# A change to a kernel

A Trainium2 kernel in raw Bass. Each change is traced through the code before it is run; then its result is given, and at the end why.

## The inputs

From the reference program:

~~~python
D_MODEL = 1024
BATCH = 1
SEQ = 2048
DEPTH = 1
CHUNK = 128
A_GROUPS = 8
A_GROUP_DIM = D_MODEL // A_GROUPS
A_WIDTH = A_GROUPS * A_GROUP_DIM
B_HEADS = 8
B_HEAD_DIM = D_MODEL // B_HEADS
B_WIDTH = B_HEADS * B_HEAD_DIM
Q_BLOCK = 128
EPS = 1e-6
IN_WIDTHS = (A_WIDTH, A_WIDTH, A_WIDTH, B_WIDTH, B_WIDTH, B_WIDTH, B_WIDTH, D_MODEL, D_MODEL)
IN_PROJ_WIDTH = sum(IN_WIDTHS)
SPLIT_POINTS = tuple(int(p) for p in np.cumsum(IN_WIDTHS)[:-1])
kernel_name = "hybrid_gmlp_stickbreaking_gated_block"
_drawn_inputs = setup_inputs
def setup_inputs(seed: int = 0) -> dict:
    key = jax.random.key(seed)
    ks = jax.random.split(key, 11)
    f32 = jnp.float32
    x = jax.random.normal(ks[0], (BATCH, SEQ, D_MODEL), f32)
    norm_in = 1.0 + 0.02 * jax.random.normal(ks[1], (DEPTH, D_MODEL), f32)
    w_in = jax.random.normal(ks[2], (DEPTH, D_MODEL, IN_PROJ_WIDTH), f32) * D_MODEL ** -0.5
    norm_v = 1.0 + 0.02 * jax.random.normal(ks[3], (DEPTH, A_WIDTH), f32)
    w_s = jax.random.normal(ks[4], (DEPTH, A_GROUPS, CHUNK, CHUNK), f32) * (0.5 * CHUNK ** -0.5)
    b_s = 1.0 + 0.02 * jax.random.normal(ks[5], (DEPTH, A_GROUPS, CHUNK), f32)
    w_o_gmlp = jax.random.normal(ks[6], (DEPTH, A_WIDTH, D_MODEL), f32) * A_WIDTH ** -0.5
    w_o_sb = jax.random.normal(ks[7], (DEPTH, B_WIDTH, D_MODEL), f32) * B_WIDTH ** -0.5
    w_out = jax.random.normal(ks[8], (DEPTH, D_MODEL, D_MODEL), f32) * D_MODEL ** -0.5
    norm_final = 1.0 + 0.02 * jax.random.normal(ks[9], (D_MODEL,), f32)
    return {"x": x, "norm_in": norm_in, "w_in": w_in, "norm_v": norm_v, "w_s": w_s,
            "b_s": b_s, "w_o_gmlp": w_o_gmlp, "w_o_sb": w_o_sb, "w_out": w_out,
            "norm_final": norm_final}
def setup_inputs(seed=0):
    import zlib
    import numpy as np
    out = dict(_drawn_inputs(seed))
    spreads = {}
    factors = {'norm_in': 5.694, 'norm_v': 8.0, 'b_s': 8.0, 'norm_final': 2.849}
    for name, (base, spread) in spreads.items():
        noise = np.random.default_rng([zlib.crc32(name.encode()), seed]).standard_normal(out[name].shape)
        drawn = base * np.exp(spread * noise) if base else spread * noise
        out[name] = __import__('jax').numpy.asarray(drawn.astype(out[name].dtype))
    for name, factor in factors.items():
        out[name] = (out[name] * factor).astype(out[name].dtype)
    return out
~~~

## The kernel

This version passes the check below. Parts that the changes do not touch are left out, as marked.

~~~python
from contextlib import ExitStack
import concourse.bass as bass
from concourse import mybir
from concourse.alu_op_type import AluOpType as ALU
ACT = mybir.ActivationFunctionType
F32 = mybir.dt.float32
F32R = mybir.dt.float32r
P = 128
D = 1024
S = 2048
KT = D // P
NT = S // P
CW = 512
NC = S // CW
HEADS = 8
GROUPS = 8
EPS = 1e-6
# ... lines 18 to 26 left out
    def sb(self, name, shape, dt=F32):
        return self.memory.enter_context(self.nc.sbuf_tensor(f"{self.prefix}_{name}", shape, dt))
    def ps(self, name, shape):
        return self.memory.enter_context(self.nc.psum_tensor(f"{self.prefix}_{name}", shape, F32))
    def sem(self, name):
        self.used.append(self.nc.alloc_semaphore(name=f"{self.prefix}_{name}"))
        return self.used[-1]
# ... lines 34 to 49 left out
P1, P6, P2, P7, P5, P4, P3 = range(7)
GROUP = S // 2
HALF_K = KT // 2
PRODUCTS_7 = 7
def norm_and_project(nc, x, norm_in, w_in, norm_v, w_s, b_s, w_o_gmlp, w, s, carried):
# ... lines 55 to 76 left out
    TILES = GROUP // P
# ... lines 78 to 88 left out
    with ExitStack() as memory:
        sc = Scope(nc, memory, "in")
# ... lines 91 to 96 left out
        x_sb = sc.sb("x_sb", [P, 2, D])
        ident = carried.ident
        gain = sc.sb("gain", [P, KT])
        sq_sum = sc.sb("sq_sum", [P, TILES, 2])
        mean_sq = sc.sb("mean_sq", [P, TILES])
        inv_rms = sc.sb("inv_rms", [P, TILES])
        minus_half = sc.sb("minus_half", [P, 1])
# ... lines 104 to 108 left out
        p1, u3, o11, o22 = (o[:, i] for i in range(4))
        u2 = carried.last
# ... lines 111 to 117 left out
        unread = a_lo[:, P3, 0:2].rearrange("p k c -> p (k c)")
        bank_a, bank_b, bank_c = ([banks[3 * b + j] for b in range(2)] for j in range(3))
# ... lines 120 to 146 left out
        right = [{P1: h11, P6: h11, P2: h21, P7: h12, P5: h12, P4: h21, P3: h22},
                 {P1: h11, P6: x_all, P2: h21, P7: h12, P5: h11, P4: h21, P3: h22}]
# ... lines 149 to 158 left out
        squared, mean_done, rms_done, scaled, turned, h_done = (
            sc.sem(n) for n in ("squared", "mean_done", "rms_done", "scaled", "turned", "h_done"))
# ... lines 161 to 165 left out
        prod = sc.sems("prod", PRODUCTS_7)
        p1_done, c11_done, u2_done, u3_done, c22_done, c21_done, c12_done = (
            sc.sem(n) for n in ("p1_done", "c11_done", "u2_done", "u3_done", "c22_done", "c21_done", "c12_done"))
# ... lines 169 to 177 left out
        mixed, gained, biased, y_done = (sc.sem(n) for n in ("mixed", "gained", "biased", "y_done"))
# ... lines 179 to 223 left out
        def _(sp):
# ... lines 225 to 293 left out
            def store_wide_12(w_):
                done = (wide_summed, wide_sum_done(w_, P3, 3)) if w_ % 2 else (gelu_done, gelu_of(w_, P3, 3))
# ... lines 296 to 347 left out
            def load_for_attention():
# ... lines 349 to 360 left out
                for i in range(ZBS):
                    rows, cols = result(i)
# ... lines 363 to 365 left out
                for i in range(2):
                    rows, cols = block_a(i)
# ... lines 368 to 444 left out
        def _(pool):
            def rms(u):
                b = u % TILES
                pool.wait_ge(mean_done, u + 1)
                pool.tensor_tensor(inv_rms[:, b:b + 1], mean_sq[:, b:b + 1], minus_half[:, :],
                                   ALU.pow).then_inc(rms_done, 1)
# ... lines 451 to 490 left out
            def add_bias(t, half):
                cols = halves_v[half]
# ... lines 493 to 547 left out
        def _(act):
            def squares(u):
                b, load = x_place(u)
                act.wait_ge(x_loaded[b], 16 * (load + 1))
                act.wait_ge(h_done, 2 * u)
                if u == TILES:
                    act.wait_ge(wide_summed, wide_sum_done(len(by_token) - 1, P4, HALF_K - 1))
                for half in range(2):
                    if half:
                        act.wait_ge(squared, 2 * (u - TILES) + 1)
                    act.activation(bank_t[:, :], x_bufs[b][:, half * CW:(half + 1) * CW], ACT.Square,
                                   scale=float(D) ** -0.5, accum_out=sq_sum[:, u % TILES, half:half + 1])\
                        .then_inc(squared, 1)
# ... lines 561 to 566 left out
            def scale(u):
# ... lines 568 to 601 left out
            def round_kt(n):
                g, in_group = divmod(n, TILES_G)
                product = n // HALF_K
# ... lines 605 to 785 left out
        def _(dve):
            def mean(u):
                b = u % TILES
                if u < TILES:
                    dve.wait_ge(first_squared, u + 1)
                    dve.tensor_scalar(mean_sq[:, b:b + 1], sq_sum[:, b, 0:1], 1.0, EPS, ALU.mult, ALU.add)\
                        .then_inc(mean_done, 1)
                    return
                dve.wait_ge(squared, 2 * (u - TILES) + 2)
                dve.tensor_scalar(mean_sq[:, b:b + 1], sq_sum[:, b, 0:1], sq_sum[:, b, 1:2], EPS, ALU.add, ALU.add)\
                    .then_inc(mean_done, 1)
            def scale(u):
# ... lines 798 to 816 left out
            def t3(j):
                cols = slice(j * P, (j + 1) * P)
# ... lines 819 to 821 left out
            def t2(j):
                cols = slice(j * P, (j + 1) * P)
# ... lines 824 to 940 left out
            def early_rest(i):
                hi, lo = halves_of(carried, w.items[i])
# ... lines 943 to 1136 left out
        def _(pe):
            def turn(u, half):
                b = x_place(u)[0] if isinstance(u, int) else LATER
                bank = turn_banks(u)[half] if isinstance(u, int) else bank_t
# ... lines 1141 to 1148 left out
                for k in range(HALF_K):
                    at = (half * HALF_K + k) * P
                    ins = pe.transpose(bank[:, k * P:(k + 1) * P], x_bufs[b][:, at:at + P], ident[:, :])
                ins.then_inc(turned, 1)
            def product(i, bank, g, n):
                pe.wait_ge(w_ready[i], n + 1)
                pe.wait_ge(a_ready[i], g + 1)
                opens = i in (P1, P6, P5, P4)
                for k in range(HALF_K):
                    hi, lo = w_hi[:, i, k], w_lo[:, i, k]
                    pe.matmul(bank[:, :], hi, a_hi[:, i, k], start=opens and k == 0, stop=False,
                              skip_group_check=True)
                    pe.matmul(bank[:, :], hi, a_lo[:, i, k], start=False, stop=False, skip_group_check=True)
                    mm = pe.matmul(bank[:, :], lo, a_hi[:, i, k], start=False, stop=k == HALF_K - 1,
                                   skip_group_check=True)
                mm.then_inc(prod[i], 1)
            def wait_wide_bank(w_, i, j):
                if i == P1 or i == P6:
# ... lines 1167 to 1170 left out
                    if i == P1:
                        sem, count = [(c11_done, FREE_2 + n6 + 1), (u3_done, FREE_2 + n6 + 1), (c12_done, FREE_2 + n6 + 1),
                                      (c11_done, FREE_2 + n7 + 1)][j]
                    else:
                        sem, count = [(u3_done, FREE_2 + n7 + 1), (c12_done, FREE_2 + n7 + 1), (c21_done, FREE_1 + n7 + 1),
                                      (h_done, 4 * TILES) if w_ else (f22_done, 1)][j]
                    pe.wait_ge(sem, count)
# ... lines 1178 to 1183 left out
            def wide_product(w_, i):
                opens = i in (P1, P6, P5, P4)
                for k in range(HALF_K):
                    n = TILES_K * w_ + HALF_K * i + k
                    hi, lo = kt_slot(w_hi, n), kt_slot(w_lo, n)
                    pe.wait_ge(kt_ready, n + 1)
                    for j in range(HALF_K):
                        bank, tokens = banks[j if i in (P1, P2, P5, P3) else HALF_K + j], slice(j * P, (j + 1) * P)
                        if k == 0:
                            wait_wide_bank(w_, i, j)
                        pe.matmul(bank[:, :], a_hi[:, i, k, tokens], hi, start=opens and k == 0, stop=False,
                                  skip_group_check=True)
                        pe.matmul(bank[:, :], a_hi[:, i, k, tokens], lo, start=False, stop=False, skip_group_check=True)
                        mm = pe.matmul(bank[:, :], a_lo[:, i, k, tokens], hi, start=False, stop=k == HALF_K - 1,
                                       skip_group_check=True)
                        if k == HALF_K - 1:
                            mm.then_inc(kt_used, 1)
                    if k < HALF_K - 1:
                        mm.then_inc(kt_used, 1)
# ... lines 1203 to 1206 left out
            def mix(t, half):
                if half:
                    pe.wait_ge(gained, 2 * t + 1)
                else:
                    wait_past(pe, gained, 2 * t)
# ... lines 1212 to 1214 left out
                for k in range(GROUPS // 2):
                    gs = slice((half * GROUPS // 2 + k) * P, (half * GROUPS // 2 + k + 1) * P)
                    mm = pe.matmul(bank_t[:, k * P:(k + 1) * P], va[t % 2][:, gs], w_scaled[:, gs], start=True, stop=True)
                mm.then_inc(mixed, 1)
            def turn_w(half):
# ... lines 1220 to 1224 left out
                for k in range(GROUPS // 2):
                    ins = pe.transpose(bank_t[:, k * P:(k + 1) * P], mask_in[:, half * GROUPS // 2 + k, :], ident[:, :])
                ins.then_inc(w_turned, 1)
# ... lines 1228 to 1232 left out
            def wait_bank(i, n):
                sem = {P1: c11_done, P6: u3_done, P5: c12_done, P4: c21_done}[i]
# ... lines 1235 to 1241 left out
            def pair(t, b, g, with_tile):
# ... lines 1243 to 1268 left out
                pe.wait_ge(c22_done, n + 1)
# ... lines 1270 to 1279 left out
            def plain_block(bank, i, a, opens, closes):
                for k in range(HALF_K):
                    hi, lo = w_hi[:, i, k], w_lo[:, i, k]
                    pe.matmul(bank[:, :], hi, a_hi[:, a, k], start=opens and k == 0, stop=False)
                    pe.matmul(bank[:, :], hi, a_lo[:, a, k], start=False, stop=False)
                    mm = pe.matmul(bank[:, :], lo, a_hi[:, a, k], start=False, stop=closes and k == HALF_K - 1)
                return mm
            def plain_11_21(bank, i, j):
# ... lines 1288 to 1292 left out
                plain_block(bank, j, P2, False, True).then_inc(plain, 1)
            def plain_12_22(bank, i, j):
                pe.wait_ge(a12_ready, 2)
                plain_block(bank, i, P4, True, False).then_inc(prod[i], 1)
                pe.wait_ge(a_ready[P3], 1)
                plain_block(bank, j, P3, False, True).then_inc(plain, 1)
            pe.wait_ge(ident_done, 1)
            for i in (P6, P7, P3, P2, P4):
                pe.sem_inc(prod[i], 1)
# ... lines 1302 to 1335 left out
PW = 2 * P
PT = PW // P
NPW = S // PW
QT = CW // P
# ... lines 1340 to 1342 left out
SLOTS = 10
# ... lines 1344 to 1351 left out
class Pieces:
# ... lines 1353 to 1395 left out
        for half in range(2):
# ... lines 1397 to 1455 left out
    def last_product(self, item):
        _, h, n = item
        return QT * self.units.index((h, n, n)) + QT - 1
# ... lines 1459 to 1478 left out
def halves_of(carried, item):
# ... lines 1480 to 1482 left out
    if which in "wo":
        rows, cols = slice(n * KT // 2, (n + 1) * KT // 2), slice(m % QT * P, (m % QT + 1) * P)
# ... lines 1485 to 1487 left out
def attention(nc, w_o_gmlp, w_o_sb, w, s, carried):
    BLOCKS = HEADS * QT
    with ExitStack() as memory:
        sc = Scope(nc, memory, "att")
# ... lines 1492 to 1508 left out
        turned, hi_copied, lo_copied, product = (sc.sem(n) for n in ("turned", "hi_copied", "lo_copied", "product"))
# ... lines 1510 to 1528 left out
        def queries(n):
            _, sup, _, r = w.pieces[n]
            return slice((QT * sup + r) * P, (QT * sup + r + 1) * P)
        @block.sync
        def _(sp):
# ... lines 1534 to 1545 left out
            def load_zb(i):
                rows, cols = result(i)
                sp.wait_ge(y_stored[i % ZBS], 16 * (i // ZBS))
                sp.dma_start(zb[i % ZBS], s["zb_T"][rows, cols]).then_inc(zb_loaded[i % ZBS], 16)
            def load_gate(i):
                rows, cols = block_a(i)
                sp.wait_ge(pa_stored[i % 2], 16 * (i // 2))
                sp.dma_start(gate[i % 2][:, :], s["ga_T"][rows, cols]).then_inc(gate_loaded[i % 2], 16)
            def store_result(i):
                rows, cols = result(i)
                sp.wait_ge(y_done, i + 1)
                sp.dma_start(s["yb_T"][rows, cols], zb[i % ZBS]).then_inc(y_stored[i % ZBS], 16)
                if ZBS <= i + 2 < HEADS * NSUP:
                    load_zb(i + 2)
            def store_block(i):
                rows, cols = block_a(i)
                sp.wait_ge(f_done, i + 1)
                sp.dma_start(s["pa_T"][rows, cols], gate[i % 2][:, :]).then_inc(pa_stored[i % 2], 16)
# ... lines 1564 to 1592 left out
        def _(pool):
            def rest_of_split(item):
                hi, lo = halves_of(carried, item)
                src, _, _ = raw_of(item)
                pool.wait_ge(split_hi, hi_of[item] + 1)
                pool.tensor_tensor(lo, src, hi.bitcast(F32), ALU.subtract).then_inc(split_done, 1)
            def weights(n):
# ... lines 1600 to 1608 left out
                pool.tensor_tensor(a, a, rest[r][:, left + 1:left + width + 1], ALU.mult).then_inc(weighted, 1)
# ... lines 1610 to 1615 left out
        def _(act):
            def split(item):
                which, m, n = item
                src, loaded, count = raw_of(item)
                act.wait_ge(loaded, count)
# ... lines 1621 to 1628 left out
                act.activation(halves_of(carried, item)[0], src, ACT.Copy).then_inc(split_hi, 1)
            def sigmoids(n):
# ... lines 1631 to 1638 left out
                act.activation(slot[n % SLOTS][:, 0:width], src, ACT.Sigmoid, scale=SCALE)
                act.activation(src, src, ACT.Sigmoid, scale=-SCALE).then_inc(rest_done, 1)
            def split_v(item):
                src, loaded, count = raw_of(item)
                act.wait_ge(loaded, count)
                if item[1]:
                    act.wait_ge(product, w.last_product(("v", item[1] - 1, item[2])) + 1)
                act.activation(halves_of(carried, item)[0], src, ACT.Copy).then_inc(v_hi_done, 1)
            def split_first_chunk(i):
                src, hi, _ = carried.first_chunk(i)
                act.wait_ge(carried.y_loaded, 16)
                act.wait_ge(z_full, len(w.pieces))
                act.activation(hi, src, ACT.Copy).then_inc(carried.y_hi_done, 1)
            def copy_weights(m):
                step, c0 = w.step_of["B", m], w.first_column(m)
                act.wait_ge(turned, step + 1)
                if m >= W_BUFS:
                    act.wait_ge(product, m - W_BUFS + 1)
                act.activation(wT_hi[m % W_BUFS][:, c0:], bank_of(step)[:, c0:], ACT.Copy).then_inc(hi_copied, 1)
# ... lines 1658 to 1669 left out
        def _(dve):
            def scan(n):
# ... lines 1672 to 1677 left out
                if n in w.diagonals:
                    ins = dve.tensor_tensor_scan(out=row[:, left + width - P:left + width][:, ::-1],
                                                 data0=z_ps[n % Z_BANKS][:, width - P:width][:, ::-1],
                                                 data1=not_older[:, ::-1], initial=row[:, left + width:left + width + 1],
                                                 op0=ALU.mult, op1=ALU.max)
                    if width == P:
                        ins.then_inc(scanned, 1)
                        return
                    ins.then_inc(scanned_first, 1)
                    dve.wait_ge(scanned_first, sum(w.width(m) > P for m in w.diagonals[:w.diagonals.index(n) + 1]))
                    width -= P
                dve.tensor_tensor_scan(out=row[:, left:left + width][:, ::-1],
                                       data0=z_ps[n % Z_BANKS][:, 0:width][:, ::-1],
                                       data1=row[:, S:S + 1].to_broadcast([P, width]),
                                       initial=row[:, left + width:left + width + 1], op0=ALU.mult,
                                       op1=ALU.bypass).then_inc(scanned, 1)
            def rest_of_v(item):
                hi, lo = halves_of(carried, item)
                src, _, _ = raw_of(item)
                dve.wait_ge(v_hi_done, w.v_of[item] + 1)
                dve.tensor_tensor(lo, src, hi.bitcast(F32), ALU.subtract).then_inc(v_lo_done, 1)
            def rest_of_first_chunk(i):
                src, hi, lo = carried.first_chunk(i)
                dve.wait_ge(carried.y_hi_done, i + 1)
                dve.tensor_tensor(lo, src, hi.bitcast(F32), ALU.subtract).then_inc(carried.y_lo_done, 1)
# ... lines 1703 to 1709 left out
            def gated_result(i):
                dve.wait_ge(product, w.turns.index((i // NSUP, NSUP - 1 - i % NSUP, 0, QT - 1)) + 1)
                dve.wait_ge(zb_loaded[i % ZBS], 16 * (i // ZBS + 1))
                dve.tensor_tensor(zb[i % ZBS], y_ps[:, :], zb[i % ZBS], ALU.mult).then_inc(y_done, 1)
            def gated_block(i):
                dve.wait_ge(f_read, KT * (i + 1))
                dve.wait_ge(gate_loaded[i % 2], 16 * (i // 2 + 1))
                dve.tensor_tensor(gate[i % 2][:, :], f_ps[:, :], gate[i % 2][:, :], ALU.mult).then_inc(f_done, 1)
# ... lines 1718 to 1732 left out
        def _(pe):
            def logits(n):
# ... lines 1735 to 1739 left out
                qs, ks = queries(n), slice(g * CW, g * CW + width)
# ... lines 1741 to 1747 left out
            def turn_weights(m):
# ... lines 1749 to 1752 left out
                for r in range(QT):
                    if QT * sup + r >= kt:
                        n = m // QT * QT + r
                        ins = pe.transpose(bank_of(step)[:, r * P:(r + 1) * P], slot[n % SLOTS][:, at:at + P],
                                           ident[:, :])
                ins.then_inc(turned, 1)
            def product_with_v(m):
                h, sup, g, kt = w.turns[m]
                c0, ks, b = w.first_column(m), slice(kt * P, (kt + 1) * P), m % W_BUFS
# ... lines 1762 to 1768 left out
                pe.matmul(y_ps[:, c0:], v_lo[:, ks], wT_hi[b][:, c0:], start=False, stop=last).then_inc(product, 1)
            def project_a(f):
# ... lines 1771 to 1774 left out
                cols = slice(r * P, (r + 1) * P)
                tokens, weights = ("a", h, j), ("w", h // NSUP * QT + r, j // (KT // 2))
                wait_split(pe, tokens, weights)
                pe.matmul(f_ps[:, :], wo_hi[:, j, cols], ya_hi[:, j], start=j == 0, stop=False)
                pe.matmul(f_ps[:, :], wo_hi[:, j, cols], ya_lo[:, j], start=False, stop=False)
                pe.matmul(f_ps[:, :], wo_lo[:, j, cols], ya_hi[:, j], start=False, stop=j == KT - 1).then_inc(f_read, 1)
# ... lines 1781 to 1789 left out
def chunk_cols(c):
    return slice(S - (c + 1) * CW, S - c * CW)
# ... lines 1792 to 1795 left out
def merge_and_project_out(nc, x, w_out, norm_final, out, s, carried):
    x_t = x.rearrange("a (t p) d -> (a t) p d", p=P)
    out_t = out.rearrange("a (t p) d -> (a t) p d", p=P)
# ... lines 1799 to 1801 left out
    CHUNKS = NSUP
    LAST_C, LAST_N = CHUNKS - 1, NPW - 1
    TILES_Y = CHUNKS * KT
    with ExitStack() as memory:
        sc = Scope(nc, memory, "b")
# ... lines 1807 to 1809 left out
        staged = [carried.buffer[0], sc.sb("staged", [P, S])[:, :]]
        sums = sc.sb("sums", [P, S])
        pieces = [staged[0], staged[1], sums[:, :], staged[0]]
        w_mid = [sc.sb(n, [P, 2, S], F32R) for n in ("w_hi", "w_lo")]
# ... lines 1814 to 1817 left out
        x_sb = [carried.as_tiles(n) for n in (2, 3)]
        p1, u2, u3 = carried.last, *(carried.buffer[4][:, i * CW:(i + 1) * CW] for i in range(2))
        gain = sc.sb("gain", [P, D])
        half_sum = sc.sb("half_sum", [P, 2, PT, 2])
        mean_sq, inv_rms = (sc.sb(n, [P, 2, PT]) for n in ("mean_sq", "inv_rms"))
        minus_half = sc.sb("minus_half", [P, 1])
        banks = [sc.ps(f"bank{i}", [P, CW]) for i in range(BANKS)]
        bank_a, bank_b, bank_c = ([banks[3 * b + j] for b in range(2)] for j in range(3))
        bank_d, unread = banks[6], banks[7]
        low, high = slice(0, HALF_K), slice(HALF_K, KT)
# ... lines 1828 to 1831 left out
        def y_half(half, n):
            c, j = divmod(n, KT)
            place = (LATER_PLACES if c else FIRST_PLACES)[j]
            return (carried.hi, carried.lo)[half][:, place // 4, place % 4 * CW:(place % 4 + 1) * CW]
        def wo(half, j, k):
            return (carried.wo if k < QT else carried.ya)[half][:, j, k % QT * P:(k % QT + 1) * P]
        def right(half, i):
            if i in (P6, P2):
                place = w_mid[half][:, i - P6]
            else:
                place = (carried.hi, carried.lo)[half][:, {P1: 4, P7: 5, P5: 2, P4: 0, P3: 1}[i]]
            return place.rearrange("p (k f) -> p k f", f=CW)
        def m_half(half, i):
            place, at = ((6, 0), (6, 1), (3, 0), (3, 1), (6, 2), (6, 3), (3, 2))[i]
            return (carried.hi, carried.lo)[half][:, place, at * CW:(at + 1) * CW].rearrange("p (k t) -> p k t", k=HALF_K)
# ... lines 1847 to 1849 left out
        row_done, full, gated, added = (sc.sem(n) for n in ("row_done", "full", "gated", "added"))
        m_stored = sc.sems("m_stored", KT)
        piece_loaded, t_done, t_stored = sc.sems("piece_loaded", HALF_K), sc.sem("t_done"), sc.sems("t_stored", HALF_K)
        raw_w_loaded, w_hi_done, w_lo_done = sc.sems("raw_w_loaded", 2), sc.sem("w_hi_done"), sc.sem("w_lo_done")
        raw_m_loaded, sum_done = sc.sems("raw_m_loaded", 2), sc.sems("sum_done", 4)
        m_hi_done, m_ready, prod = (sc.sems(n, PRODUCTS_7) for n in ("m_hi_done", "m_ready", "prod"))
        p1_done, u2_done, u3_done, c11_done, c22_done, c21_done, c12_done = (
            sc.sem(n) for n in ("p1_done", "u2_done", "u3_done", "c11_done", "c22_done", "c21_done", "c12_done"))
        x12_done, x22_done, x21_done = (sc.sem(n) for n in ("x12_done", "x22_done", "x21_done"))
# ... lines 1859 to 1864 stand in the diff
        def cols_of(half):
            return slice(half * CW, (half + 1) * CW)
        def wait_y_place(eng, n):
            c, j = divmod(n, KT)
            if c:
                before = (FIRST_PLACES if c == 1 else LATER_PLACES).index(LATER_PLACES[j])
                if before < BY_HEAD:
# ... lines 1872 to 1875 left out
        def _(sp):
# ... lines 1877 to 1884 left out
            def load_pa(c, k):
                if KT * c + k >= RING:
                    sp.wait_ge(added, KT * c + k - RING + 1)
                sp.dma_start(pa[k % RING], s["pa_T"][k * P:(k + 1) * P, chunk_cols(c)]).then_inc(pa_loaded[k % RING], 16)
            def load_piece(k):
                if k == 3:
                    sp.wait_ge(t_stored[0], 16)
                sp.dma_start(pieces[k].rearrange("p (a f) -> p a f", f=D), w_k[:, k:KT:HALF_K, :]).then_inc(piece_loaded[k], 16)
# ... lines 1893 to 1895 left out
            def load_block(i):
# ... lines 1897 to 1899 left out
                else:
                    sp.wait_ge(w_lo_done, i - 1)
                src = {P1: w_k[:, low, 0:CW], P6: ws_k[:, 3], P2: w_k[:, high, 0:CW], P7: ws_k[:, 1], P5: ws_k[:, 0],
                       P4: ws_k[:, 2], P3: w_k[:, high, CW:D]}[i]
                sp.dma_start(raw_w[i % 2], src).then_inc(raw_w_loaded[i % 2], 16)
            def store_m(c, k):
                sp.wait_ge(added, KT * c + k + 1)
                sp.dma_start(s["m_T"][k * P:(k + 1) * P, chunk_cols(c)], gate[k]).then_inc(m_stored[k], 16)
            def load_m(n):
                if n == 0:
                    sp.wait_ge(y_lo_done, TILES_Y)
                elif n == 1:
                    sp.wait_ge(w_lo_done, P4 + 1)
                else:
                    for i in (P1, P2, P4):
                        sp.wait_ge(m_ready[i], n - 1)
# ... lines 1916 to 1920 left out
            def load_x(n):
# ... lines 1922 to 1928 left out
                sp.dma_start(x_sb[n % 2], x_t[at:at + PT].rearrange("t p d -> p t d")).then_inc(x_loaded[n % 2], 16)
            def store_tile(n, t):
                sp.wait_ge(o_done[t], n + 1)
                sp.dma_start(out_t[tile(n, t)], x_sb[n % 2][:, t]).then_inc(stored[t], 16)
# ... lines 1933 to 1936 left out
            rows, cols = result(last)
            sp.wait_ge(carried.y_done, last + 1)
            sp.dma_start(s["yb_T"][rows, cols], carried.zb[last % ZBS]).then_inc(carried.y_stored[last % ZBS], 16)
# ... lines 1940 to 1963 left out
            for c in range(1, CHUNKS):
# ... lines 1965 to 1974 left out
                if c == 1:
                    load_block(P1)
                    load_block(P6)
                    sp.dma_start(gain[:, :], norm_final.unsqueeze(0).to_broadcast([P, D])).then_inc(gain_loaded, 16)
# ... lines 1979 to 1994 left out
                store_m(LAST_C, k)
            load_x(1)
            for n in range(NPW):
                if n + 2 < NPW:
                    load_m(n + 2)
                if n:
                    store_tile(n - 1, 1)
# ... lines 2002 to 2010 stand in the diff
        @block.gpsimd
        def _(pool):
            def w_sums(k):
                w11, w12, w21, w22 = (pieces[k][:, i * CW:(i + 1) * CW] for i in range(4))
                pool.wait_ge(piece_loaded[k], 16)
                pool.tensor_tensor(w11, w12, w11, ALU.subtract).then_inc(t_done, 1)
                pool.tensor_tensor(w12, w22, w12, ALU.subtract).then_inc(t_done, 1)
# ... lines 2018 to 2021 left out
            def add_a(c, k):
# ... lines 2023 to 2025 left out
                pool.tensor_tensor(gate[k], gate[k], pa[k % RING], ALU.add).then_inc(added, 1)
            def m_sums(n):
# ... lines 2028 to 2030 left out
                if n:
                    pool.wait_ge(m_ready[P5], n)
                else:
                    pool.wait_ge(t_stored[2], 16)
                pool.tensor_tensor(s1, m21, m22, ALU.add).then_inc(sum_done[0], 1)
                wait_past(pool, m_ready[P6], n)
                pool.wait_ge(sum_done[0], n + 1)
                pool.tensor_tensor(s2, s1, m11, ALU.subtract).then_inc(sum_done[1], 1)
                wait_past(pool, m_ready[P7], n)
                pool.tensor_tensor(s3, m11, m21, ALU.subtract).then_inc(sum_done[2], 1)
                wait_past(pool, m_ready[P3], n)
                pool.wait_ge(sum_done[1], n + 1)
                pool.tensor_tensor(s4, m12, s2, ALU.subtract).then_inc(sum_done[3], 1)
            def add_u2(n):
                x12 = x_sb[n % 2][:, 0, cols_of(1)]
                pool.wait_ge(x_loaded[n % 2], 16 * (n // 2 + 1))
                pool.wait_ge(u2_done, n + 1)
                pool.tensor_tensor(x12, x12, u2, ALU.add).then_inc(x12_done, 1)
            def add_u3(n):
                x21, x22 = (x_sb[n % 2][:, 1, cols_of(half)] for half in range(2))
                pool.wait_ge(u3_done, n + 1)
                pool.tensor_tensor(x22, x22, u3, ALU.add).then_inc(x22_done, 1)
                pool.tensor_tensor(x21, x21, u3, ALU.add).then_inc(x21_done, 1)
            def rms(n, t):
                b = n % 2
                pool.wait_ge(mean_done[t], n + 1)
                pool.tensor_tensor(inv_rms[:, b, t:t + 1], mean_sq[:, b, t:t + 1], minus_half[:, :],
                                   ALU.pow).then_inc(rms_done[t], 1)
            pool.memset(minus_half[:, :], -0.5).then_inc(half_set, 1)
# ... lines 2060 to 2066 left out
                    add_a(c, k)
            for n in range(NPW):
                if n:
                    rms(n - 1, 0)
                    if n < LAST_N:
                        m_sums(n + 1)
                if n == 0:
                    m_sums(1)
                add_u2(n)
                add_u3(n)
                rms(n, 1)
            rms(LAST_N, 0)
        @block.scalar
        def _(act):
            def round_y(n):
                act.wait_ge(y_loaded[n % RING], 16 * (n // RING))
                wait_y_place(act, n)
                act.activation(y_half(0, n), y_raw[n % RING], ACT.Copy).then_inc(y_hi_done, 1)
            def round_w(i):
                act.wait_ge(raw_w_loaded[i % 2], 16 * (i // 2 + 1))
                if i in (P7, P5, P4):
                    act.wait_ge(row_done, BY_HEAD * LAST_C + HALF_K)
                elif i == P3:
                    act.wait_ge(full, TILES_Y)
                act.activation(right(0, i), raw_w[i % 2], ACT.Copy).then_inc(w_hi_done, 1)
            def round_m(i, n):
# ... lines 2093 to 2096 left out
                if n:
                    act.wait_ge(prod[i], n)
# ... lines 2099 to 2104 left out
                act.activation(m_half(0, i), left(i, n), ACT.Copy).then_inc(m_hi_done[i], 1)
            def store_m(c, k):
                act.wait_ge(added, KT * c + k + 1)
                act.dma_start(s["m_T"][k * P:(k + 1) * P, chunk_cols(c)], gate[k]).then_inc(m_stored[k], 16)
            def keep_p1(n):
                act.wait_ge(prod[P1], n + 1)
                wait_past(act, u3_done, n)
                act.activation(p1, bank_a[n % 2][:, :], ACT.Copy).then_inc(p1_done, 1)
            def squares(n, t, half, done):
                before, count = {(0, 0): (0, 2 * n), (1, 1): (0, 2 * n + 1), (1, 0): (1, 2 * n + 1), (0, 1): (1, 2 * n + 2)}[t, half]
                wait_past(act, squared[before], count)
                act.wait_ge(done, n + 1)
                act.activation(unread[:, :], x_sb[n % 2][:, t, cols_of(half)], ACT.Square, scale=float(D) ** -0.5,
                               accum_out=half_sum[:, n % 2, t, half:half + 1]).then_inc(squared[t], 1)
# ... lines 2119 to 2141 left out
            for n in range(NPW):
# ... lines 2143 to 2147 left out
                if n < LAST_N:
                    round_m(P1, n + 1)
                    round_m(P6, n + 1)
                squares(n, 0, 0, c11_done)
                if n < LAST_N:
                    round_m(P2, n + 1)
                    round_m(P7, n + 1)
                    round_m(P5, n + 1)
                squares(n, 1, 1, c22_done)
                if n < LAST_N:
                    round_m(P4, n + 1)
# ... lines 2159 to 2167 stand in the diff
            def rest_y(n):
                dve.wait_ge(y_hi_done, n + 1)
                dve.tensor_tensor(y_half(1, n), y_raw[n % RING], y_half(0, n).bitcast(F32), ALU.subtract)\
                    .then_inc(y_lo_done, 1)
            def rest_w(i):
                dve.wait_ge(w_hi_done, i + 1)
                dve.tensor_tensor(right(1, i), raw_w[i % 2], right(0, i).bitcast(F32), ALU.subtract).then_inc(w_lo_done, 1)
            def rest_w_quarter(i, q):
                cols = slice(q * HALF_K // 4, (q + 1) * HALF_K // 4)
                dve.wait_ge(w_hi_done, i + 1)
                ins = dve.tensor_tensor(right(1, i)[:, cols], raw_w[i % 2][:, cols], right(0, i)[:, cols].bitcast(F32),
                                        ALU.subtract)
                if q == 3:
                    ins.then_inc(w_lo_done, 1)
            def rest_m(i, n):
                if n < NPW:
                    dve.wait_ge(m_hi_done[i], n + 1)
                    dve.tensor_tensor(m_half(1, i), left(i, n), m_half(0, i).bitcast(F32), ALU.subtract)\
                        .then_inc(m_ready[i], 1)
            def gated_b(c, k):
                dve.wait_ge(full, KT * c + k + 1)
                dve.wait_ge(gate_loaded[k], 16 * (c + 1))
                dve.tensor_tensor(gate[k], banks[k][:, :], gate[k], ALU.mult).then_inc(gated, 1)
            def mean(n, t):
                b = n % 2
                dve.wait_ge(squared[t], 2 * (n + 1))
                dve.tensor_scalar(mean_sq[:, b, t:t + 1], half_sum[:, b, t, 0:1], half_sum[:, b, t, 1:2], EPS,
                                  ALU.add, ALU.add).then_inc(mean_done[t], 1)
            def finish(n, t):
                tile_ = x_sb[n % 2][:, t]
                dve.wait_ge(rms_done[t], n + 1)
                dve.scalar_tensor_tensor(tile_, tile_, inv_rms[:, n % 2, t:t + 1], gain[:, :], ALU.mult, ALU.mult)\
                    .then_inc(o_done[t], 1)
            def sum_x11(n, b, x11):
                dve.wait_ge(prod[P2], n + 1)
                dve.wait_ge(x_loaded[b], 16 * (n // 2 + 1))
                dve.tensor_tensor(x11, bank_a[b][:, :], x11, ALU.add).then_inc(c11_done, 1)
            def pair(n):
                b = n % 2
                x11, x12 = (x_sb[b][:, 0, cols_of(half)] for half in range(2))
                x21, x22 = (x_sb[b][:, 1, cols_of(half)] for half in range(2))
                if n:
                    finish(n - 1, 1)
                    mean(n - 1, 0)
                    finish(n - 1, 0)
                dve.wait_ge(prod[P6], n + 1)
                dve.wait_ge(p1_done, n + 1)
                if n:
                    dve.wait_ge(x12_done, n)
                else:
                    dve.wait_ge(added, TILES_Y - RING + 1)
                dve.tensor_tensor(u2, bank_b[b][:, :], p1, ALU.add).then_inc(u2_done, 1)
                if n == 0:
                    rest_w(P3)
                    rest_m(P3, 0)
                    rest_m(P1, 1)
                else:
                    rest_m(P1, n + 1)
                    rest_m(P6, n + 1)
                if n:
                    sum_x11(n, b, x11)
                    rest_m(P2, n + 1)
                dve.wait_ge(prod[P7], n + 1)
                if n:
                    dve.wait_ge(x21_done, n)
                else:
                    dve.wait_ge(added, TILES_Y - RING + 2)
                dve.tensor_tensor(u3, bank_b[b][:, :], p1, ALU.add).then_inc(u3_done, 1)
                if n == 0:
                    sum_x11(n, b, x11)
                if n:
# ... lines 2239 to 2249 stand in the diff
                if n == 0:
# ... lines 2251 to 2261 stand in the diff
                        rest_y(n)
                early = RING if c else RING - 1
                for j in range(early):
                    rest_y(KT * (c + 1) + j)
                for i in [(), (P1, P6), (P2,)][c]:
                    rest_w(i)
                for k in range(KT):
# ... lines 2269 to 2273 left out
            for i in (P1, P2, P6, P7):
                rest_m(i, 0)
            for k in range(KT):
                gated_b(LAST_C, k)
                if 1 <= k < 5:
                    rest_w_quarter(P4, k - 1)
            rest_m(P5, 0)
            rest_m(P4, 0)
# ... lines 2282 to 2294 stand in the diff
                n = KT * c + j
                pe.matmul(banks[k][:, :], wo(0, j, k), y_half(0, n), start=j == 0, stop=False, skip_group_check=True)
                pe.matmul(banks[k][:, :], wo(0, j, k), y_half(1, n), start=False, stop=False, skip_group_check=True)
                return pe.matmul(banks[k][:, :], wo(1, j, k), y_half(0, n), start=False, stop=j == KT - 1,
                                 skip_group_check=True)
            def product(i, bank, n):
                pe.wait_ge(w_lo_done, i + 1)
                pe.wait_ge(m_ready[i], n + 1)
                opens = i in (P1, P6, P5, P4)
                for k in range(HALF_K):
                    hi, lo = m_half(0, i)[:, k], m_half(1, i)[:, k]
                    pe.matmul(bank[:, :], hi, right(0, i)[:, k], start=opens and k == 0, stop=False, skip_group_check=True)
                    pe.matmul(bank[:, :], hi, right(1, i)[:, k], start=False, stop=False, skip_group_check=True)
# ... lines 2308 to 2313 stand in the diff
                    for k in range(KT):
                        if c and j == 0:
                            pe.wait_ge(gated, KT * (c - 1) + k + 1)
                        mm = outer(c, j, k)
                    mm.then_inc(row_done, 1)
                for k in range(KT):
                    for j in range(BY_HEAD, KT):
                        if k == 0:
                            pe.wait_ge(y_lo_done, KT * c + j + 1)
                        mm = outer(c, j, k)
                    mm.then_inc(full, 1)
            for n in range(NPW):
# ... lines 2326 to 2330 left out
                product(P1, bank_a[b], n)
# ... lines 2332 to 2334 left out
                    pe.wait_ge(gated, KT * LAST_C + 3 * b + 2)
                product(P6, bank_b[b], n)
                pe.wait_ge(p1_done, n + 1)
                product(P2, bank_a[b], n)
                pe.wait_ge(u2_done, n + 1)
                product(P7, bank_b[b], n)
                if n >= 2:
# ... lines 2342 to 2355 stand in the diff
        self.buffer = [sc.sb("stage", [P, S])[:, :], *(self.wide[:, n * S:(n + 1) * S] for n in range(4))]
        self.raw = [self.buffer[1 + n // QT][:, n % QT * CW:(n % QT + 1) * CW] for n in range(RAWS)]
        self.zb = [self.buffer[3][:, n * CW:(n + 1) * CW] for n in range(ZBS)]
        self.gate = [self.buffer[0][:, n * CW:(n + 1) * CW] for n in range(2)]
        self.slots = [self.buffer[b][:, n * CW:(n + 1) * CW] for b, n in ((4, 0), (4, 1), (4, 2), (4, 3), (0, 2), (0, 3), (3, 3))]
        self.hi, self.lo = (sc.sb(n, [P, 7, S], F32R) for n in ("hi", "lo"))
        self.q, self.k, self.v = ((self.hi[:, n], self.lo[:, n]) for n in (0, 1, 4))
        self.ya, self.wo = ([half[:, n:n + 2].rearrange("p a (k t) -> p (a k) t", t=CW) for half in (self.hi, self.lo)]
                            for n in (2, 5))
        self.ident = sc.sb("ident", [P, P])
        self.not_older = sc.sb("not_older", [P, P])
        self.last = sc.sb("last", [P, CW])[:, :]
# ... lines 2368 to 2375 left out
    def first_chunk(self, i):
        place = FIRST_PLACES[i]
        cols = slice(place % 4 * CW, (place % 4 + 1) * CW)
        return [self.buffer[1][:, i * CW:(i + 1) * CW], self.hi[:, place // 4, cols], self.lo[:, place // 4, cols]]
# ... lines 2380 to 2383 left out
def hybrid_block(nc, x, norm_in, w_in, norm_v, w_s, b_s, w_o_gmlp, w_o_sb, w_out, norm_final, out):
    s = {n: nc.dram_tensor(n, [D, S], F32, kind="Internal").ap()
         for n in ("uz_T", "q_T", "k_T", "zb_T", "ga_T", "gb_T", "ya_T", "pa_T", "yb_T", "m_T")}
    for n in ("va", "vb"):
        s[n] = nc.dram_tensor(n, [S, D], F32, kind="Internal").ap()
    s["v_sums"] = nc.dram_tensor("v_sums", [2, 4, D // 2, CW], F32, kind="Internal").ap()
    s["w_sums"] = nc.dram_tensor("w_sums", [4, D // 2, CW], F32, kind="Internal").ap()
    with ExitStack() as memory:
        sc = Scope(nc, memory, "carried")
# ... lines 2393 to 2399 left out
def kernel(**inputs):
# ... lines 2401 to 2409 left out
    out = nc.dram_tensor("out", [1, S, D], F32, kind="ExternalOutput").ap()
# ... lines 2411 to 2413 left out
~~~

## The check

Each version is built for the chip and then run in the instruction-level simulator with its race detector on. The run must end, and the outputs must be finite and agree with the reference within bounds. A version can fail by a data race, a semaphore race, a deadlock, NaN or inf, wrong values, a read of memory that it has not written, or a refusal by the build. The simulator fills memory that was never written with NaN and refuses most reads of bytes that still belong to an earlier tile.

## Change 1, to the kernel above

~~~diff
--- before.py
+++ after.py
@@ -1859,6 +1859,12 @@
         x_loaded, stored = sc.sems("x_loaded", 2), sc.sems("stored", PT)
         squared, mean_done, rms_done, o_done = (sc.sems(n, PT) for n in ("squared", "mean_done", "rms_done", "o_done"))
         half_done, half_stored = sc.sem("half_done"), sc.sem("half_stored")
+        tail_product, tail_added, tail_squared, tail_gained, tail_mean, tail_scaled = (
+            sc.sem(f"tail_{n}") for n in ("product", "added", "squared", "gained", "mean", "scaled"))
+        tail_sum, tail_part = sc.sb("tail_sum", [P, 2]), sc.sb("tail_part", [P, 1])
+        tail_bank = (bank_c[LAST_N % 2], bank_c[1 - LAST_N % 2])
+        QW = CW // 2
+        quarter = [slice(q * QW, (q + 1) * QW) for q in range(2)]
         block = memory.enter_context(nc.Block())
         def tile(n, t):
             return NT - PT * (n + 1) + t
@@ -2002,9 +2008,10 @@
                     store_tile(n - 1, 0)
                 if 1 <= n < LAST_N:
                     load_x(n + 1)
+            sp.wait_ge(tail_scaled, 1)
             store_tile(LAST_N, 1)
-            sp.wait_ge(half_done, 2)
-            sp.dma_start(out_t[tile(LAST_N, 0)][:, cols_of(1)], x_sb[LAST_N % 2][:, 0, cols_of(1)]).then_inc(half_stored, 16)
+            sp.wait_ge(half_done, 1)
+            sp.dma_start(out_t[tile(LAST_N, 0)][:, cols_of(0)], x_sb[LAST_N % 2][:, 0, cols_of(0)]).then_inc(half_stored, 16)
             sp.wait_ge(stored[0], 16 * LAST_N)
             sp.wait_ge(stored[1], 16 * NPW)
             sp.wait_ge(half_stored, 32)
@@ -2159,9 +2166,26 @@
                 squares(n, 1, 0, c21_done)
                 if n < LAST_N:
                     round_m(P3, n + 1)
-                squares(n, 0, 1, c12_done)
-            act.wait_ge(half_done, 1)
-            act.dma_start(out_t[tile(LAST_N, 0)][:, cols_of(0)], x_sb[LAST_N % 2][:, 0, cols_of(0)]).then_inc(half_stored, 16)
+                    squares(n, 0, 1, c12_done)
+            x12, x21 = x_sb[LAST_N % 2][:, 0, cols_of(1)], x_sb[LAST_N % 2][:, 1, cols_of(0)]
+            def tail_squares(q):
+                if q:
+                    act.wait_ge(tail_squared, q)
+                else:
+                    act.wait_ge(squared[1], 2 * NPW)
+                act.wait_ge(tail_added, q + 1)
+                act.activation(unread[:, quarter[q]], x12[:, quarter[q]], ACT.Square, scale=float(D) ** -0.5,
+                               accum_out=tail_sum[:, q:q + 1]).then_inc(tail_squared, 1)
+            tail_squares(0)
+            act.wait_ge(tail_gained, 3)
+            act.wait_ge(rms_done[1], NPW)
+            act.activation(x21, p1, ACT.Copy, scale=inv_rms[:, LAST_N % 2, 1:2]).then_inc(tail_scaled, 1)
+            tail_squares(1)
+            act.wait_ge(tail_gained, 5)
+            act.wait_ge(rms_done[0], NPW)
+            act.activation(x12, u2, ACT.Copy, scale=inv_rms[:, LAST_N % 2, 0:1]).then_inc(tail_scaled, 1)
+            act.wait_ge(tail_scaled, 2)
+            act.dma_start(out_t[tile(LAST_N, 0)][:, cols_of(1)], x12).then_inc(half_stored, 16)
             act.wait_ge(half_stored, 32)
         @block.vector
         def _(dve):
@@ -2239,11 +2263,19 @@
                     rest_m(P7, n + 1)
                 dve.wait_ge(prod[P5], n + 1)
                 dve.wait_ge(x22_done, n + 1)
-                dve.tensor_tensor(x22, bank_c[b][:, :], x22, ALU.add).then_inc(c22_done, 1)
+                if n < LAST_N:
+                    dve.tensor_tensor(x22, bank_c[b][:, :], x22, ALU.add).then_inc(c22_done, 1)
+                else:
+                    for q in range(2):
+                        ins = dve.tensor_tensor(x22[:, quarter[q]], tail_bank[q][:, quarter[q]], x22[:, quarter[q]], ALU.add)
+                    ins.then_inc(c22_done, 1)
                 if n:
                     rest_m(P5, n + 1)
                 else:
                     rest_m(P6, 1)
+                if n == LAST_N:
+                    tail_gain(x11, x11, 0, squared[0], 2 * n + 1)
+                    tail_gain(x22, x22, 1, squared[1], 2 * n + 1)
                 dve.wait_ge(prod[P4], n + 1)
                 dve.wait_ge(x21_done, n + 1)
                 dve.tensor_tensor(x21, bank_d[:, :], x21, ALU.add).then_inc(c21_done, 1)
@@ -2251,11 +2283,47 @@
                     for i in (P2, P7, P5):
                         rest_m(i, 1)
                 rest_m(P4, n + 1)
+                if n < LAST_N:
+                    mean(n, 1)
+                    dve.wait_ge(prod[P3], n + 1)
+                    dve.wait_ge(x12_done, n + 1)
+                    dve.tensor_tensor(x12, bank_c[b][:, :], x12, ALU.add).then_inc(c12_done, 1)
+                    rest_m(P3, n + 1)
+            def tail_gain(out, in_, half, done, count):
+                dve.wait_ge(done, count)
+                dve.tensor_tensor(out, in_, gain[:, cols_of(half)], ALU.mult).then_inc(tail_gained, 1)
+            def tail():
+                n, b = LAST_N, LAST_N % 2
+                x11, x12 = (x_sb[b][:, 0, cols_of(half)] for half in range(2))
+                x21, x22 = (x_sb[b][:, 1, cols_of(half)] for half in range(2))
+                def tail_add(q):
+                    dve.wait_ge(tail_product, q + 1)
+                    dve.tensor_tensor(x12[:, quarter[q]], tail_bank[q][:, quarter[q]], x12[:, quarter[q]], ALU.add)\
+                        .then_inc(tail_added, 1)
+                def tail_gain_x12(q):
+                    dve.wait_ge(tail_added, q + 1)
+                    dve.tensor_tensor(u2[:, quarter[q]], x12[:, quarter[q]], gain[:, CW + q * QW:CW + (q + 1) * QW], ALU.mult)\
+                        .then_inc(tail_gained, 1)
+                tail_gain(p1, x21, 0, c21_done, NPW)
                 mean(n, 1)
-                dve.wait_ge(prod[P3], n + 1)
-                dve.wait_ge(x12_done, n + 1)
-                dve.tensor_tensor(x12, bank_c[b][:, :], x12, ALU.add).then_inc(c12_done, 1)
-                rest_m(P3, n + 1)
+                dve.wait_ge(x12_done, NPW)
+                tail_add(0)
+                tail_gain_x12(0)
+                dve.wait_ge(rms_done[1], NPW)
+                dve.wait_ge(tail_gained, 2)
+                dve.tensor_scalar(x22, x22, inv_rms[:, b, 1:2], None, ALU.mult).then_inc(o_done[1], 1)
+                dve.wait_ge(squared[0], 2 * n + 1)
+                dve.wait_ge(tail_squared, 1)
+                dve.tensor_scalar(tail_part[:, :], half_sum[:, b, 0, 0:1], tail_sum[:, 0:1], EPS,
+                                  ALU.add, ALU.add).then_inc(tail_mean, 1)
+                tail_add(1)
+                tail_gain_x12(1)
+                dve.wait_ge(tail_squared, 2)
+                dve.wait_ge(tail_mean, 1)
+                dve.tensor_scalar(mean_sq[:, b, 0:1], tail_sum[:, 1:2], tail_part[:, 0:1], 0.0,
+                                  ALU.add, ALU.add).then_inc(mean_done[0], 1)
+                dve.wait_ge(rms_done[0], NPW)
+                dve.tensor_scalar(x11, x11, inv_rms[:, b, 0:1], None, ALU.mult).then_inc(half_done, 1)
             for c in range(LAST_C):
                 if c == 0:
                     for n in range(RING, KT):
@@ -2282,13 +2350,7 @@
             dve.wait_ge(gain_loaded, 16)
             for n in range(NPW):
                 pair(n)
-            finish(LAST_N, 1)
-            mean(LAST_N, 0)
-            dve.wait_ge(rms_done[0], NPW)
-            for half in range(2):
-                part = x_sb[LAST_N % 2][:, 0, cols_of(half)]
-                dve.scalar_tensor_tensor(part, part, inv_rms[:, LAST_N % 2, 0:1], gain[:, cols_of(half)],
-                                         ALU.mult, ALU.mult).then_inc(half_done, 1)
+            tail()
         @block.tensor
         def _(pe):
             def outer(c, j, k):
@@ -2308,6 +2370,21 @@
                     mm = pe.matmul(bank[:, :], lo, right(0, i)[:, k], start=False, stop=k == HALF_K - 1,
                                    skip_group_check=True)
                 mm.then_inc(prod[i], 1)
+            def last_product(i, done):
+                pe.wait_ge(w_lo_done, i + 1)
+                pe.wait_ge(m_ready[i], NPW)
+                for bank, cols in zip(tail_bank, quarter):
+                    for k in range(HALF_K):
+                        hi, lo = m_half(0, i)[:, k], m_half(1, i)[:, k]
+                        pe.matmul(bank[:, cols], hi, right(0, i)[:, k, cols], start=i == P5 and k == 0, stop=False,
+                                  skip_group_check=True)
+                        pe.matmul(bank[:, cols], hi, right(1, i)[:, k, cols], start=False, stop=False, skip_group_check=True)
+                        mm = pe.matmul(bank[:, cols], lo, right(0, i)[:, k, cols], start=False, stop=k == HALF_K - 1,
+                                       skip_group_check=True)
+                    if i == P3:
+                        mm.then_inc(done, 1)
+                if i == P5:
+                    mm.then_inc(done, 1)
             for c in range(CHUNKS):
                 for j in range(BY_HEAD):
                     pe.wait_ge(y_lo_done, KT * c + j + 1)
@@ -2342,14 +2419,21 @@
                     pe.wait_ge(c12_done, n - 1)
                 else:
                     pe.wait_ge(gated, KT * LAST_C + 3 * b + 3)
-                product(P5, bank_c[b], n)
+                if n < LAST_N:
+                    product(P5, bank_c[b], n)
+                else:
+                    pe.wait_ge(c12_done, n)
+                    last_product(P5, prod[P5])
                 if n:
                     pe.wait_ge(c21_done, n)
                 else:
                     pe.wait_ge(gated, KT * LAST_C + 7)
                 product(P4, bank_d, n)
                 pe.wait_ge(c22_done, n + 1)
-                product(P3, bank_c[b], n)
+                if n < LAST_N:
+                    product(P3, bank_c[b], n)
+                else:
+                    last_product(P3, tail_product)
 class Carried:
     def __init__(self, sc):
         self.wide = sc.sb("wide", [P, 4 * S])
~~~

### Trace

1. The diff, in order.
- Setup: six `tail_*` semaphores, `tail_sum` [P,2], `tail_part` [P,1], `tail_bank`, and `quarter` slices 0:256 and 256:512.
- SP: waits `tail_scaled` 1 before `store_tile(LAST_N, 1)`; after `half_done` 1 it stores columns 0:512 of tile 0.
- ACT: the last `squares(n, 0, 1, ...)` becomes two `tail_squares`; two scaled copies are added, and the DMA of x12.
- DVE: the x22 add is split, two `tail_gain` calls enter `pair`, the c12 part is kept for n < 7, and `tail()` replaces the finish code.
- PE: `last_product` for P5 and P3 at n = 7, plus a wait on `c12_done`.

2. Numbers. NPW = 2048/256 = 8, so LAST_N = 7 and b = 1. `bank_c` is [banks[2], banks[5]], so `tail_bank` = (banks[5], banks[2]). Quarter 0 uses bank 5 columns 0:256 and quarter 1 uses bank 2 columns 256:512, so one index serves both the bank column and the x column.

3. Is bank 2 free when the last P5 writes it? Its last reader is the x12 add of pair 6, which increments `c12_done` to 7. PE waits `c12_done` 6 from the old line and then `pe.wait_ge(c12_done, n)`, which is 7. Bank 5 was last read in pair 5, covered by 6. Pair 6 needs only `prod[P3]` 7, issued earlier on PE, so the new wait cannot cycle.

4. Accumulation. `start=i == P5 and k == 0` is true once per bank, and each bank has its own start. The Trainium skill (PSUM) says the start clears the written bits of the whole bank and later matmuls add where bits are set. P5 sets the bits on its 256 columns and P3, with start False, adds on exactly those columns. No other group opens in either bank. Each quarter runs all four k with the three hi/lo terms.

5. Product counts. P5 increments `prod[P5]` once, after both quarters, reaching 8, the value DVE waits for. P3 increments `tail_product` to 1 and 2 and leaves `prod[P3]` at 7. The DVE wait for `prod[P3]` n+1 now runs only to n = 6; `round_m(P3, 7)` needs 7. `m_ready[i]` reaches 8 through `rest_m(i, 7)` in pair 6.

6. Could DVE and PE meet in one bank? The split x22 add reads banks 5 and 2 and increments `c22_done` on its second instruction. `rest_w_quarter` likewise signals several in-order DVE instructions through the last. PE waits `c22_done` 8 before P3. During P3, quarter 0 in bank 5 is finished when `tail_product` is 1; DVE reads bank 5 while PE fills bank 2. Bank 2 is read only at 2. `unread` is bank 7. No conflict.

7. ACT square chain at n = 7. `squares(7,0,0)` takes `squared[0]` from 14 to 15, (1,1) takes `squared[1]` to 15, (1,0) to 16. `tail_squares(0)` waits `squared[1]` 16 and `tail_added` 1; `tail_squares(1)` waits `tail_squared` 1 and `tail_added` 2. So `unread` writes stay ordered. `squared[0]` ends at 15; the only printed waiter for 16, `mean(7, 0)`, is gone.

8. DVE in-place gains in `pair(7)`. x11 waits `squared[0]` 15, which follows `c11_done` 8 and ACT's read. x22 waits `squared[1]` 15, which follows `c22_done` 8. Columns of `gain` are half 0 for x11 and half 1 for x22. `tail_gained` becomes 2. ACT can reach both squares without anything later from DVE, so this stalls nobody for ever.

9. Reuse of p1 and u2. `tail_gain(p1, x21, 0, c21_done, NPW)` writes p1 after its last readers, the u2 and u3 adds on DVE, with later DVE waits (`x22_done` 8 follows `u3_done` 8) between. ACT's last write of p1 was covered by `p1_done` 8. u2 is written only after `x12_done` 8, which Pool gives after reading u2. Both are 512 columns wide. `tail_gained` goes 3, then 4 and 5 for the x12 quarters, with `gain` columns 512:768 and 768:1024.

10. Tile 1. `mean(7, 1)` waits `squared[1]` 16; Pool's `rms(7, 1)` gives `rms_done[1]` 8. ACT waits `tail_gained` 3 and that count, then overwrites x21 from p1; both readers of x21 (its own square, DVE's gain) have completed. DVE scales x22 after `tail_gained` 2 and takes `o_done[1]` from 7 to 8. SP waits `tail_scaled` 1 and `o_done[1]` 8, so both halves are present before the store.

11. Tile 0 mean. `tail_part` = half_sum[:,1,0,0] + tail_sum[0] + EPS, after `squared[0]` 15 and `tail_squared` 1. Then `mean_sq` = tail_sum[1] + tail_part + 0 after `tail_squared` 2 and `tail_mean` 1. EPS enters once; the four half-row squares carry the same 1/D scale. `mean_done[0]` goes from 7 (mean(6, 0) in pair 7) to 8, which Pool's last `rms` awaits.

12. Does ACT's overwrite of x12 collide? It waits `tail_gained` 5 (DVE reads over) and `rms_done[0]` 8, which follows `tail_squared` 2 (ACT reads over). inv_rms entries 0 and 1 are separate bytes. Its DMA waits `tail_scaled` 2. x11 is scaled after its gain was covered by the wait on `tail_gained` 2; `half_done` 1 releases SP. The two stores raise `half_stored` to 32, and both engines wait only for the full sum.

13. Deadlock walk. ACT blocks at `tail_gained` 3 and `rms_done[1]` 8; DVE supplies both before it needs `tail_squared` 2. DVE needs `tail_squared` 1, which ACT issues before those waits. Pool runs add_u2, add_u3, rms(7,1), rms(7,0), matching DVE's order. No circle.

14. Space. Carried: 32768 + 8192 + 114688 + 512 + 512 + 2048 = 158720 bytes. This scope: 8192 + 8192 + 32768 + 4096 + 68 = 53316. The sum is 212036 against about 212,800, leaving about 800 before any omitted allocations. The growth is 12 bytes, or 64 if each tensor is rounded to 32. Omitted lines keep this from closing entirely, but the increase is tiny.

15. Operand legality. The [P,1] scale on ScalarE and [P,1] scalars on VectorE are forms the skill's ScalarE and VectorE pages allow. PSUM operands appear one per VectorE instruction, and ScalarE writes fp32 to PSUM. Whether the builder takes `ACT.Copy` with a pointer scale, or `tensor_scalar` without a second operation, is not shown in the printed lines.

16. Weighing. No fault was found. The riskiest new access is P5's write of bank 2 at n = 7, closed by `pe.wait_ge(c12_done, n)`; next is ACT's overwrite of x12, closed by `tail_gained` 5 and `rms_done[0]` 8. Remaining doubt is in builder forms and space. The forecast is a pass.

Verdict before the run: it passes the check (chance of passing: 88 in 100).

### Result

The version passed the check.

## Why change 1 passed

A near version failed with a data race:

~~~text
PsumBankConflict: PSUM bank conflict (core 0): DVE READ(b_bank5) and the earlier PE WRITE(b_bank5) both use PSUM bank 5, partitions 0-31, and nothing orders them: the earlier instruction is PE instruction #11553 and engine DVE is only synchronized with PE instructions through #11541.
Prior Instruction I-29546 :  PE Matmult out=[dt.float32@b_bank5_set+256:[[512, 128], [1, 256]]] in=[dt.float32r@carried_hi_set+3840:[[14336, 128], [1, 256]], dt.float32r@carried_lo_set+7552:[[14336, 128], [1, 128]]] start_tensor_calc=False stop_tensor_calc=True tile_size=(128, 128) tile_position=(0, 0)  update:S[b_tail_product]++1
[cut]
~~~

From that version to this one (the hunks that bear on the fault; 4 others are left out):

~~~diff
--- before.py
+++ after.py
@@ -1862,5 +1862,6 @@
         tail_product, tail_added, tail_squared, tail_gained, tail_mean, tail_scaled = (
             sc.sem(f"tail_{n}") for n in ("product", "added", "squared", "gained", "mean", "scaled"))
-        tail_sum = sc.sb("tail_sum", [P, 2])
+        tail_sum, tail_part = sc.sb("tail_sum", [P, 2]), sc.sb("tail_part", [P, 1])
+        tail_bank = (bank_c[LAST_N % 2], bank_c[1 - LAST_N % 2])
         QW = CW // 2
         quarter = [slice(q * QW, (q + 1) * QW) for q in range(2)]
@@ -2263,5 +2264,10 @@
                 dve.wait_ge(prod[P5], n + 1)
                 dve.wait_ge(x22_done, n + 1)
-                dve.tensor_tensor(x22, bank_c[b][:, :], x22, ALU.add).then_inc(c22_done, 1)
+                if n < LAST_N:
+                    dve.tensor_tensor(x22, bank_c[b][:, :], x22, ALU.add).then_inc(c22_done, 1)
+                else:
+                    for q in range(2):
+                        ins = dve.tensor_tensor(x22[:, quarter[q]], tail_bank[q][:, quarter[q]], x22[:, quarter[q]], ALU.add)
+                    ins.then_inc(c22_done, 1)
                 if n:
                     rest_m(P5, n + 1)
@@ -2293,5 +2299,5 @@
                 def tail_add(q):
                     dve.wait_ge(tail_product, q + 1)
-                    dve.tensor_tensor(x12[:, quarter[q]], bank_c[b][:, quarter[q]], x12[:, quarter[q]], ALU.add)\
+                    dve.tensor_tensor(x12[:, quarter[q]], tail_bank[q][:, quarter[q]], x12[:, quarter[q]], ALU.add)\
                         .then_inc(tail_added, 1)
                 def tail_gain_x12(q):
@@ -2367,15 +2371,19 @@
                                    skip_group_check=True)
                 mm.then_inc(prod[i], 1)
-            def last_product(bank):
-                pe.wait_ge(w_lo_done, P3 + 1)
-                pe.wait_ge(m_ready[P3], NPW)
-                for cols in quarter:
+            def last_product(i, done):
+                pe.wait_ge(w_lo_done, i + 1)
+                pe.wait_ge(m_ready[i], NPW)
+                for bank, cols in zip(tail_bank, quarter):
                     for k in range(HALF_K):
-                        hi, lo = m_half(0, P3)[:, k], m_half(1, P3)[:, k]
-                        pe.matmul(bank[:, cols], hi, right(0, P3)[:, k, cols], start=False, stop=False, skip_group_check=True)
-                        pe.matmul(bank[:, cols], hi, right(1, P3)[:, k, cols], start=False, stop=False, skip_group_check=True)
-                        mm = pe.matmul(bank[:, cols], lo, right(0, P3)[:, k, cols], start=False, stop=k == HALF_K - 1,
+                        hi, lo = m_half(0, i)[:, k], m_half(1, i)[:, k]
+                        pe.matmul(bank[:, cols], hi, right(0, i)[:, k, cols], start=i == P5 and k == 0, stop=False,
+                                  skip_group_check=True)
+                        pe.matmul(bank[:, cols], hi, right(1, i)[:, k, cols], start=False, stop=False, skip_group_check=True)
+                        mm = pe.matmul(bank[:, cols], lo, right(0, i)[:, k, cols], start=False, stop=k == HALF_K - 1,
                                        skip_group_check=True)
-                    mm.then_inc(tail_product, 1)
+                    if i == P3:
+                        mm.then_inc(done, 1)
+                if i == P5:
+                    mm.then_inc(done, 1)
             for c in range(CHUNKS):
                 for j in range(BY_HEAD):
@@ -2412,5 +2420,9 @@
                 else:
                     pe.wait_ge(gated, KT * LAST_C + 3 * b + 3)
-                product(P5, bank_c[b], n)
+                if n < LAST_N:
+                    product(P5, bank_c[b], n)
+                else:
+                    pe.wait_ge(c12_done, n)
+                    last_product(P5, prod[P5])
                 if n:
                     pe.wait_ge(c21_done, n)
@@ -2422,5 +2434,5 @@
                     product(P3, bank_c[b], n)
                 else:
-                    last_product(bank_c[b])
+                    last_product(P3, tail_product)
 class Carried:
     def __init__(self, sc):
~~~

The place most likely to break is the last P3 product, which DVE starts reading before PE has finished it. The near version kept both quarters in `bank_c[b]`, which is bank 5. `tail_add(0)` was released by `tail_product` 1 while PE went on to write columns 256:512 of the same bank.

The message names PE #11553 writing `b_bank5_set+256` and carrying a `tail_product` increment, so it is the last matmul of the second quarter. DVE was ordered only through #11541, twelve instructions earlier, and one quarter is 4 × 3 = 12 matmuls. The DVE read is not printed, but it is likely `tail_add(0)`. Disjoint columns did not help: the message, and the Trainium skill's PSUM page, count a conflict by bank and 32-partition quadrant.

This version pairs quarters with banks in `zip(tail_bank, quarter)`, giving bank 5 for 0:256 and bank 2 for 256:512. `tail_add` and the split x22 add read through the same `tail_bank[q]`. P5 moves too, so P3 adds to its own partial sums. The extra `pe.wait_ge(c12_done, n)`, with value 7, orders P5's write of bank 2 after pair 6's x12 read. Removing that wait alone was not run.

On a chip. No chip run of this version is shown, and a pass in the simulator leaves that open.

The trace in hindsight. The forecast was right. Step 6 decided it: DVE reads bank 5 while PE fills bank 2, and bank 2 is read only at `tail_product` 2. Steps 2 to 4 supply the bank map, the `c12_done` 7 wait and the per-bank start.

Step 3 is false in "Pair 6 needs only `prod[P3]` 7": before its x12 add, pair 6 also waits for `x12_done` 7, `x21_done` 7, `x22_done` 7 and other counts. Its finding stands.

Step 11 is false in "the four half-row squares": the mean of tile 0 sums one half-row square and two quarter-row squares. All of them use `scale=float(D) ** -0.5`, so its finding stands. Step 13 is loose in "DVE supplies both": DVE supplies `tail_gained` 3, but `rms_done[1]` 8 comes from Pool's `rms(7, 1)`, which DVE's `mean(7, 1)` releases. The absence of a cycle stands.

Step 14 rested on left-out allocations and step 15 on unprinted builder rules. The pass settles that the space fits and that the build takes `ACT.Copy` with a pointer scale and `tensor_scalar` with `None`.

To carry over. When a product is cut into column parts so that another engine can read the first part early, check that the part still being written lies in a different PSUM bank, and that the bank borrowed for it has been released by its previous reader.
